# A change to a kernel

A Trainium2 kernel in Tile. Each change is traced through the code before it is run; then its result is given, and at the end why.

## The inputs

From the reference program:

~~~python
D_MODEL = 1024
BATCH = 1
SEQ = 1024
DEPTH = 2
CTX_LEN = 256
GRID_W = 64
D_BRANCH = D_MODEL // 2
N_EVEN = (DEPTH + 1) // 2
N_ODD = DEPTH // 2
POOL_WINDOWS = (2, 4, 8, 16)
POOL_GROUP = D_BRANCH // len(POOL_WINDOWS)
SHORT_CONV_W = 3
RWKV_HEAD = 64
RWKV_HEADS = D_BRANCH // RWKV_HEAD
D_DECAY_LORA = 32
D_AAA_LORA = 32
D_GATE_LORA = 96
CONF_CONV_W = 31
EVEN_IN = 6 * D_BRANCH
ODD_IN = 8 * D_BRANCH
NORM_EPS = 1e-6
LNX_EPS = 64e-5
CONF_LN_EPS = 1e-5
_first_inputs = first_inputs
_narrow_inputs = first_inputs
DEPTH_2 = 1
N_ATT_HEADS = 8
ATT_HEAD_DIM = 64
ATT_WIDTH = N_ATT_HEADS * ATT_HEAD_DIM
KV_LATENT = 128
IDX_HEADS = 4
IDX_DIM = 64
TOPK_MAX = 256
Q_BLOCK = 128
N_MLP_GROUPS = 8
MLP_GROUP_DIM = 64
MLP_WIDTH = N_MLP_GROUPS * MLP_GROUP_DIM
CHUNK = 128
MIX_WIDTH = ATT_WIDTH + MLP_WIDTH
D_FF = 2816
DEEPNORM_ALPHA = float((2 * DEPTH_2) ** 0.25)
DEEPNORM_BETA = float((8 * DEPTH_2) ** -0.25)
LN_EPS = 1e-5
_first_inputs_2 = second_inputs
def setup_inputs(seed=0):
    out = dict(first_inputs(seed))
    for name, value in second_inputs(seed + 1).items():
        if name != "x":
            out[name + "_2"] = value
    return out
def setup_inputs(seed=0):
    import zlib
    import numpy as np
    out = dict(_drawn_inputs(seed))
    spreads = {}
    factors = {'kv_norm_g_2': 2.745}
    for name, (base, spread) in spreads.items():
        noise = np.random.default_rng([zlib.crc32(name.encode()), seed]).standard_normal(out[name].shape)
        drawn = base * np.exp(spread * noise) if base else spread * noise
        out[name] = __import__('jax').numpy.asarray(drawn.astype(out[name].dtype))
    for name, factor in factors.items():
        out[name] = (out[name] * factor).astype(out[name].dtype)
    return out
~~~

## The kernel

This version passes the check below. Parts that the changes do not touch are left out, as marked.

~~~python
import math
import numpy as np
from contextlib import contextmanager, ExitStack
import concourse.bass as bass
import concourse.tile as tile
from concourse import mybir
from concourse.masks import make_identity
F32=mybir.dt.float32; F32R=mybir.dt.float32r; I32=mybir.dt.int32
AF=mybir.ActivationFunctionType; ALU=mybir.AluOpType
PSUM=bass.MemoryType.PSUM
AX=mybir.AxisListType.X
class K:
    def __init__(s, tc, es):
        s.tc=tc; s.nc=tc.nc; s.es=es
        s.cp=es.enter_context(tc.tile_pool(name="const",bufs=1))
        s.sp=es.enter_context(tc.tile_pool(name="small",bufs=4))
# ... lines 17 to 20 left out
    def weights(s, raw, hl, **kw):
        s.n+=1
        old=(getattr(s,'wp',None),getattr(s,'nraw',0),getattr(s,'nhl',0))
        with s.tc.tile_pool(name="w%d"%s.n,bufs=1,**kw) as s.wp:
            s.nraw=raw; s.nhl=hl
            yield
        s.wp,s.nraw,s.nhl=old
    @contextmanager
    def psum(s, **tags):
        s.n+=1
        with s.tc.tile_pool(name="psum%d"%s.n,bufs=1,space=PSUM) as s.pp:
            s.ptags=tags
            yield
# ... lines 34 to 39 stand in the diff
        shp=list(ap.shape); hp,nh=(s.wp,s.nhl) if pool is None else (pool,1)
        raw=s.wp.tile([128,1024],F32,tag="raw",bufs=s.nraw,name="raw%d"%s.n)
        hi=hp.tile([128,1024],F32R,tag="hi" if pool is None else "hi%d"%s.n,bufs=nh,name="hi%d"%s.n)
        lo=hp.tile([128,1024],F32R,tag="lo" if pool is None else "lo%d"%s.n,bufs=nh,name="lo%d"%s.n)
        n=int(np.prod(shp[1:]))
        nc.sync.dma_start(raw[:,:n],ap if len(shp)==2 else ap.rearrange("p a b -> p (a b)"))
        nc.scalar.copy(hi[:,:n],raw[:,:n])
        nc.vector.tensor_tensor(lo[:,:n],raw[:,:n],hi[:,:n],op=ALU.subtract)
        return hi,lo
    def mm3(s,ps,lt,rt,start,stop):
        t=s.nc.tensor
        t.matmul(ps,lt[1],rt[0],start=start,stop=False)
        t.matmul(ps,lt[0],rt[1],start=False,stop=False)
        t.matmul(ps,lt[0],rt[0],start=False,stop=stop)
# ... lines 54 to 89 left out
def rows(k,pool,drams,nm):
    r=[]
    for j,d in enumerate(drams):
        t=pool.tile([128,d.shape[1]],F32,name="%s_%d"%(nm,j)); k.nc.sync.dma_start(t,d.broadcast_to([128,d.shape[1]])); r.append(t)
# ... lines 94 to 102 left out
def inv_counts(L):
    t=np.arange(L); r=[]
    for w in (2,4,8,16):
        lo=np.clip(t-w//2,0,L); hi=np.clip(t-w//2+w,0,L); r.append(np.float32(1)/(hi-lo).astype(np.float32))
# ... lines 107 to 124 left out
def host1(d):
# ... lines 126 to 130 left out
    h['g1']=c4(d['g1'][0]); h['g2']=d['g2'][0]
# ... lines 132 to 137 left out
    v['r_k']=fm(d['r_k'][0].reshape(-1))
# ... lines 139 to 141 left out
def host1b(d):
# ... lines 143 to 146 left out
    h['wa2z']=z; h['g2']=d['g2'][0]; h['id32']=np.eye(32,dtype=np.float32).reshape(1,1024)
# ... lines 148 to 170 left out
class Ada:
# ... lines 172 to 181 left out
    def rows(s,j):
        k=s.k; nc=k.nc
        acc=[k.ps("a"),k.ps("a")]
        for kk in range(8):
            W=k.w(s.w[128*kk:128*kk+128,1024*j:1024*j+1024])
            for q in (1,0):
                for e in range(2):
                    nc.tensor.matmul(acc[e][0:4],s.c4[:,kk],W[q][:,512*e:512*e+512],start=kk==0 and q==1,stop=kk==7 and q==0)
# ... lines 190 to 195 left out
    def feat(s,j,dst,norm=None):
# ... lines 197 to 200 left out
        if norm is None: nc.vector.tensor_copy(dst,t3)
        else: nc.vector.scalar_tensor_tensor(dst,t3,1.0,norm.unsqueeze(2).broadcast_to([128,8,2]),op0=ALU.add,op1=ALU.mult)
# ... lines 203 to 209 left out
def rms_T(k, pool, srcs, G, B, c, eps, hT=None, col0=0, dst=None):
    nc=k.nc; n=len(srcs); xs=[]
    for ap in srcs:
# ... lines 213 to 218 left out
        xs.append(x)
    N=128*n
    for kk in range(8):
        p=k.ps("b"); k.n+=1
        for t in range(n): nc.tensor.transpose(p[:,128*t:128*t+128],xs[t][:,128*kk:128*kk+128],k.ident)
        tmp=pool.tile([128,384],F32,tag="mod",bufs=2,name="mod%d"%k.n)
        nc.scalar.activation(tmp[:,:N],p[:,:N],AF.Identity,scale=G[:,kk,c:c+1],bias=B[:,kk,c:c+1])
        if dst is not None:
            s=pool.tile([128,2,384],F32R,tag="hls",bufs=1,name="hls%d"%k.n)
            nc.vector.tensor_copy(s[:,0,:N],tmp[:,:N]); nc.vector.tensor_tensor(s[:,1,:N],tmp[:,:N],s[:,0,:N],op=ALU.subtract)
            nc.sync.dma_start(dst[:,kk],s.bitcast(F32)[:,:,:N]); continue
        nc.vector.tensor_copy(hT[0][:,kk,col0:col0+N],tmp[:,:N])
        nc.vector.tensor_tensor(hT[1][:,kk,col0:col0+N],tmp[:,:N],hT[0][:,kk,col0:col0+N],op=ALU.subtract)
def layer0(k, I, es, x1d, xc1d, gd, adao, xh):
    nc=k.nc; tc=k.tc; V=k.vec
    AP=es.enter_context(tc.tile_pool(name="l0a",bufs=1)); Y=es.enter_context(tc.tile_pool(name="l0y",bufs=1)); N=es.enter_context(tc.tile_pool(name="l0n",bufs=2))
    G=AP.tile([128,8,2],F32,name="adaGe"); B=AP.tile([128,8,2],F32,name="adaBe")
    with k.weights(7,6,side="right"):
        ae=Ada(k,AP,I['cc'],I['ada_we'],I['ada_be'],"e"); ae.feat(0,B); ae.feat(1,G,V('norm_e'))
    eh=ExitStack(); P=eh.enter_context(tc.tile_pool(name="l0h",bufs=1,side="right")); T=eh.enter_context(tc.tile_pool(name="l0t",bufs=2,side="right"))
    gates=[(P if c else Y).tile([128,1024],F32,name="gate%d"%c) for c in range(2)]
    pw=P.tile([128,4,128],F32,name="poolw"); nc.sync.dma_start(pw,I['pool_w'])
    inv={}
    for nm,L in (('x',64),('c',256)):
        inv[nm]=P.tile([128,4,L],F32,name="inv"+nm); nc.sync.dma_start(inv[nm].rearrange("p a b -> p (a b)"),I['inv_'+nm].broadcast_to([128,4*L]))
    def nxt(tt):
        q,a=tt[0]; o=a if q=='c' else 256+a
        rms_T(k,N,[(xc1d if q=='c' else x1d)[a:a+128] for q,a in tt],adao[0],adao[1],1 if q=='c' else 0,1e-6,dst=xh[:,:,:,o:o+128*len(tt)])
    chunks=[[('c',0,256),('x',0,384)],[('x',384,320),('x',704,320)]]
    for ci,subs in enumerate(chunks):
        hT=[P.tile([128,8,640],F32R,tag="h%d"%j,name="h%d_%d"%(j,ci)) for j in range(2)]
        yT=[Y.tile([128,8,640],F32R,tag="y%d"%j,name="y%d_%d"%(j,ci)) for j in range(2)]
# ... lines 251 to 258 left out
        for i in range(4):
# ... lines 260 to 263 left out
            if ci==0 and i==3: ao.feat(1,adao[0],V('norm_o'))
# ... lines 265 to 268 left out
            for j in (0,1,4,2,3,5):
                w=k.w(I['in_e'][4*j+i]); c0=0
                for si,(q,s0,n) in enumerate(subs):
                    L=256 if q=='c' else 64; nl=n//L
                    lin=lambda ap: ap.rearrange("p (a b) -> p a b",b=L)
                    p=k.ps("f"); k.n+=1; nm="%d"%k.n
                    for kk in range(8):
                        k.mm3(p[:,:n],[w_[:,128*kk:128*kk+128] for w_ in w],[h[:,kk,c0:c0+n] for h in hT],kk==0,kk==7)
                    pl=lin(p[:,:n])
                    if j==0:
                        U=T.tile([128,nl,L+16],F32,tag="U",name="U"+nm)
                        nc.gpsimd.memset(U[:,:,0:8],0.0); nc.gpsimd.memset(U[:,:,8+L:16+L],0.0)
                        nc.scalar.copy(U[:,:,8:8+L],pl)
                        cur=U; W_=L+16; s=1
                        while s<(2<<i):
                            k.n+=1
                            nx=T.tile([128,nl,L+16],F32,tag="U2",name="U2_%d"%k.n)
                            nc.vector.tensor_tensor(nx[:,:,:W_-s],cur[:,:,:W_-s],cur[:,:,s:W_],op=ALU.add)
                            cur=nx; W_-=s; s*=2
                        o=8-(1<<i)
                        pd=T.tile([128,nl,L],F32,tag="pd",name="pd"+nm)
                        nc.vector.tensor_tensor(pd,cur[:,:,o:o+L],inv[q][:,i:i+1,:].broadcast_to([128,nl,L]),op=ALU.mult)
                        nc.vector.tensor_tensor(pd,pd,U[:,:,8:8+L],op=ALU.subtract)
                        st['pd',si]=pd
                    elif j==1:
# ... lines 294 to 297 left out
                        nc.vector.scalar_tensor_tensor(sz[:,:n],p2[:,:n],V('pool_scale')[:,i:i+1],sz[:,:n],op0=ALU.mult,op1=ALU.mult)
# ... lines 299 to 302 left out
                    elif j==2:
# ... lines 304 to 307 left out
                        sw=V('sconv')[:,3*i:3*i+3]
# ... lines 309 to 320 left out
        for half in range(2):
            W=[k.w(I['out_e'][half,j]) for j in range(4)]
            cs=slice(512*half,512*half+512)
            for ti,(q,a) in enumerate(tt):
                k.n+=1
                xr=N.tile([128,512],F32,tag="xr",name="xr%d"%k.n); nc.sync.dma_start(xr,src(q,a)[:,cs])
                p=k.ps("f")
                for kk in range(8):
                    k.mm3(p,[y[:,kk,128*ti:128*ti+128] for y in yT],[w_[:,512*(kk%2):512*(kk%2)+512] for w_ in W[kk//2]],kk==0,kk==7)
                t=N.tile([128,512],F32,tag="xo",name="xo%d"%k.n)
                nc.vector.tensor_tensor(t,p,gates[1 if q=='c' else 0][:,cs],op=ALU.mult)
                nc.gpsimd.tensor_tensor(t,t,xr,op=ALU.add)
                nc.sync.dma_start((xc1d if q=='c' else x1d)[a:a+128,cs],t)
# ... lines 334 to 362 stand in the diff
        k=s.k; nc=k.nc; k.n+=1
        z=s.F.tile([128,258],F32,tag=s.tag,bufs=2,name="%s_%d"%(s.tag,k.n))
        nc.scalar.copy(z[:,1:257],p)
        if c<2: nc.gpsimd.memset(z[:,0:1],0.0)
        else: nc.gpsimd.tensor_scalar(z[:,0:1],s.prev[:,256:257],1.0,1.0,op0=ALU.mult,op1=ALU.mult); nc.gpsimd.tensor_scalar(s.prev[:,257:258],z[:,1:2],1.0,1.0,op0=ALU.mult,op1=ALU.mult); s.out(c-1,s.prev)
        s.prev=z
        if c in (0,4): nc.gpsimd.memset(z[:,257:258],0.0); s.last=(c,z)
    def flush(s):
        if s.last: s.out(*s.last); s.last=None
    def out(s,c,z):
        k=s.k; nc=k.nc; k.n+=1
        n=s.F.tile([128,256],F32,tag="nb"+s.tag[-1] if s.tag[0]=='u' else "nb",bufs=1,name="nb%d"%k.n)
        nc.vector.tensor_tensor(n,z[:,0:256],z[:,2:258],op=ALU.add)
        s.fn(c,z[:,1:257],n)
def lora(k,I,es,xh,lwd,sgd):
    nc=k.nc; V=k.vec
    F=es.enter_context(k.tc.tile_pool(name="lo",bufs=1,side="right"))
    om=F.tile([128,24],F32,name="omu"); hm=F.tile([128,24],F32,name="hmu")
    nc.vector.tensor_scalar(om,V('mu'),-1.0,1.0,op0=ALU.mult,op1=ALU.add)
    nc.vector.tensor_scalar(hm,V('mu'),0.5,None,op0=ALU.mult)
    wa=[None]+[F.tile([128,4,128],F32,name="wa%d"%j) for j in (1,2)]; g1=[None]+[F.tile([128,4,96],F32,name="g1_%d"%j) for j in (1,2)]
# ... lines 384 to 389 left out
    def done(i):
        def f(c,z,n):
# ... lines 392 to 394 left out
            t=F.tile([128,256],F32,tag="lw",bufs=2,name="lw%d"%k.n)
            p=k.ps("a")[:,:256]
            for j in range(4):
                for e in range(2): nc.tensor.matmul(p,wa[1+e][:,j],got[c,j][e],start=j==0 and e==0,stop=j==3 and e==1)
            nc.scalar.activation(t[0:64],p[0:64],AF.Tanh); nc.scalar.copy(t[64:128],p[64:128])
            nc.sync.dma_start(lwd[:,256*c:256*c+256],t)
            if c:
                p=k.ps("a")[:96,:256]; t=F.tile([96,256],F32,tag="sgl",bufs=2,name="sgl%d"%k.n)
                for j in range(4):
                    for e in range(2): nc.tensor.matmul(p,g1[1+e][:,j],got[c,j][e],start=j==0 and e==0,stop=j==3 and e==1)
                nc.scalar.activation(t,p,AF.Sigmoid); nc.sync.dma_start(sgd[:,256*c-256:256*c],t)
        return f
    sh=[Shift(k,F,"uz%d"%i,done(i)) for i in range(4)]
    def sink(b,c,p):
# ... lines 409 to 418 stand in the diff
    BO=P.tile([128,2],F32,name="BO"); nc.gpsimd.memset(BO,0.0); nc.gpsimd.memset(BO[0:64,0:1],1.0); nc.gpsimd.memset(BO[64:128,1:2],1.0)
    E2=P.tile([2,128],F32,name="E2"); nc.sync.dma_start(E2,I['e2'])
    BD=P.tile([128,128],F32,name="BD"); nc.gpsimd.memset(BD,0.0)
    for h in range(2): nc.gpsimd.memset(BD[64*h:64*h+64,64*h:64*h+64],1.0)
# ... lines 423 to 433 stand in the diff
            nc.scalar.activation(q,y,AF.Square,scale=V('k_k')[:,i:i+1])
            p=k.ps("f")
            for a in range(2): nc.tensor.matmul(p[:,2*a:2*a+2],q[:,128*a:128*a+128],BO,start=True,stop=True)
            ss=k.sp.tile([128,4],F32,tag="kss",name="kss"+nm); rn=k.sp.tile([128,4],F32,tag="krn",name="krn"+nm); tm=k.sp.tile([128,4],F32,tag="ktm",name="ktm"+nm)
            nc.vector.tensor_scalar(ss,p[:,:4],1e-30,None,op0=ALU.max)
            g=nc.gpsimd
            g.tensor_tensor(rn,ss,k.mhalf.broadcast_to([128,4]),op=ALU.pow)
# ... lines 441 to 449 stand in the diff
            nc.scalar.copy(rT,p[:2,:256])
            p=k.ps("f")[:,:256]
            nc.tensor.matmul(p,E2,rT,start=True,stop=True)
            nc.vector.scalar_tensor_tensor(t[:,1],t[:,0],V('k_k')[:,i:i+1],p,op0=ALU.mult,op1=ALU.mult)
# ... lines 454 to 468 stand in the diff
        def sink(b,c,p):
            cs=slice(256*c-256,256*c); k.n+=1
# ... lines 471 to 478 stand in the diff
        for a in range(1,16):
            for o in (a,-a):
                n=64*(16-a); s0=max(0,64*o); d0=max(0,-64*o)
                nc.vector.scalar_tensor_tensor(acc[:,d0:d0+n],H[:,s0:s0+n],cw[:,15+o:16+o],acc[:,d0:d0+n],op0=ALU.mult,op1=ALU.add)
            if a%4==0: yield
        nc.sync.dma_start(S['C'][i],acc)
    def silu(p,dst):
# ... lines 486 to 491 stand in the diff
            c=F.tile([128,4,256],F32,tag="big",bufs=2,name="cin%d"%t)
            cc,cz=c[:,:,0:128],c[:,:,128:256]
            nc.sync.dma_start(cc,f3(S['Call'])); nc.sync.dma_start(cz,f3(S['zdall']))
            p=k.ps("f")
            for i in range(4): nc.tensor.transpose(p[:,128*i:128*i+128],cc[:,i],ident)
            st=k.sp.tile([128,6],F32,tag="cst",name="cst%d"%t); mv=k.sp.tile([128,2],F32,tag="cmv",name="cmv%d"%t)
            nc.vector.bn_stats(st,p); nc.vector.bn_aggr(mv,st)
            rs=k.rstd(mv[:,1:2],1e-5)
            nc.vector.tensor_scalar(cc,p.rearrange("p (a b) -> p a b",a=4),mv[:,0:1],rs,op0=ALU.subtract,op1=ALU.mult)
            p=k.ps("f")
            for i in range(4): nc.tensor.transpose(p[:,128*i:128*i+128],cc[:,i],ident)
            for i in range(4): nc.vector.tensor_scalar(cc[:,i],p[:,128*i:128*i+128],V('conf_g')[:,i:i+1],V('conf_lb')[:,i:i+1],op0=ALU.mult,op1=ALU.add)
            nc.gpsimd.tensor_tensor(cz,cz,cc,op=ALU.mult)
            nc.scalar.activation(cc,cc,AF.Sigmoid)
            nc.gpsimd.tensor_tensor(cz,cz,cc,op=ALU.mult)
            nc.sync.dma_start(f3(S['yd']),cz)
            yield
    w0h=P.tile([128,8],F32,name="w0h"); a0h=P.tile([128,8],F32,name="a0h"); omka=P.tile([128,4],F32,name="omka")
    nc.vector.tensor_scalar(w0h,V('w0'),0.5,None,op0=ALU.mult); nc.vector.tensor_scalar(a0h,V('a0'),0.5,None,op0=ALU.mult)
    nc.vector.tensor_scalar(omka,V('k_a'),-1.0,1.0,op0=ALU.mult,op1=ALU.add)
    ones=P.tile([128,64],F32,name="rones"); nc.gpsimd.memset(ones,1.0)
    MK=[]; RM=[]
    for d in range(2):
        m=P.tile([128,2,64],F32,name="MK%d"%d)
# ... lines 516 to 520 left out
        MK.append(m)
        r=P.tile([128,4,64],F32,name="RM%d"%d); nc.gpsimd.memset(r,1.0); nc.gpsimd.memset(r[:,:,0:1] if d==0 else r[:,:,63:64],0.0); RM.append(r)
    NZ=2
    Z=[[P.tile([128,4,128],F32,name="Z%d_%d"%(j,h)) for h in range(2)] for j in range(NZ)]
# ... lines 525 to 527 left out
    SI=[P.tile([128,2,64],F32,name="SI%d"%j) for j in range(NS)]
    for j in range(NS):
        nc.vector.tensor_copy(SI[j][64:128,0],ident[64:128,64:128]); nc.vector.tensor_copy(SI[j][0:64,1],ident[0:64,0:64])
    TU=[[P.tile([128,4,64],F32,name="TU%d_%d"%(d,j)) for j in range(2)] for d in range(2)]
    for d in range(2):
        for j in range(2):
            for h in range(2):
                f,s=d,1-d
                nc.gpsimd.memset(TU[d][j][64*h+32*s:64*h+32*s+32,:,32*f:32*f+32],0.0)
    cnt={'z':0,'si':0,'tu':0}
    H=[slice(0,64),slice(64,128)]
    gmem=lambda d,g: g if d==0 else [0,4,3,2,1][g]
    W2={}
    def s1(u,i,d,g):
        gm=gmem(d,g); c0=256*gm; isx=gm>0; nm="%d_%d"%(u,g)
        if g==0: W2[u]=T.tile([128,2,128],F32,tag="W2",bufs=1,name="W2_%d"%u); nc.sync.dma_start(W2[u],I['wa2z'][:,d,:,128*i:128*i+128])
        ld=T.tile([128,3,256],F32,tag="ld",name="ld"+nm); nl=3 if isx else 2
# ... lines 545 to 551 stand in the diff
        nc.scalar.activation(tw,p[:,0:256],AF.Tanh,scale=0.5,bias=w0h[:,q]); nc.scalar.activation(ta,p[:,256:512],AF.Tanh,scale=0.5,bias=a0h[:,q])
        nc.gpsimd.tensor_scalar(tw,tw,CDEC/2,CDEC/2,op0=ALU.mult,op1=ALU.add)
        L=T.tile([128,256],F32,tag="L",name="L"+nm)
        rm=RM[d].rearrange("p a b -> p (a b)")
        if d==0: nc.vector.tensor_tensor_scan(L,rm,tw,0.0,op0=ALU.mult,op1=ALU.add)
        else: nc.vector.tensor_tensor_scan(L[:,::-1],rm[:,::-1],tw[:,::-1],0.0,op0=ALU.mult,op1=ALU.add)
        L3=L.rearrange("p (a b) -> p a b",b=64)
        Pp=T.tile([128,4,65],F32,tag="Pp",name="Pp"+nm); Pi=L3
        pt,pv,one,pc=(slice(1,65),slice(0,64),slice(0,1),slice(64,65)) if d==0 else (slice(0,64),slice(1,65),slice(64,65),slice(0,1))
        nc.gpsimd.memset(Pp[:,:,one],1.0)
        nc.scalar.activation(Pp[:,:,pt],L3,AF.Exp,scale=-1.0); nc.scalar.activation(L3,L3,AF.Exp)
        r3=lambda t: t.rearrange("p (a b) -> p a b",b=64)
        R=T.tile([128,4,9,64],F32,tag="R1",bufs=2,name="R"+nm)
# ... lines 565 to 568 left out
        nc.gpsimd.tensor_scalar(ka,ta,V('k_a')[:,i:i+1],omka[:,i:i+1],op0=ALU.mult,op1=ALU.add)
# ... lines 570 to 579 left out
        ps=[k.ps("a") for h in range(2)]; p4=[p.rearrange("p (a b c) -> p a b c",a=4,b=2) for p in ps]
# ... lines 581 to 583 left out
        ps=[k.ps("a") for h in range(2)]; p3=[p[:,:256].rearrange("p (a b) -> p a b",a=4) for p in ps]
# ... lines 585 to 590 left out
        PC=T.tile([128,4,1],F32,tag="PC",bufs=LAG+4,name="PC"+nm); nc.gpsimd.tensor_scalar(PC,Pp[:,:,pc],1.0,1.0,op0=ALU.mult,op1=ALU.mult)
        n=9 if isx else 5
        nc.sync.dma_start(S['rec'][u%3][:,4*g:4*g+4,:n],R[:,:,:n])
        return PC
    def elim(u,d):
        rec=S['rec'][u%3]; el=S['el'][u%2]
# ... lines 597 to 602 left out
        for e,nm,(ja,jb) in ((nc.vector,"V",(NCUT,32) if d==0 else (0,32-NCUT)),(nc.gpsimd,"P",(0,NCUT) if d==0 else (32-NCUT,32))):
            U=T.tile([80,32,jb-ja],F32,tag="elU"+nm,bufs=1,name="elU%s%d"%(nm,u)); t_=T.tile([80,256 if nm=="P" else 128],F32,tag="elT"+nm,bufs=1,name="elT%s%d"%(nm,u))
# ... lines 605 to 614 left out
            Us.append((ja,jb,U))
        W=T.tile([80,32,32],F32,tag="elM",bufs=1,name="elW%d"%u)
        for ja,jb,U in Us: nc.scalar.copy(W[:,ja:jb],U.rearrange("p a b -> p b a"))
        wr(el[:,1],W,0,32)
    def s2(u,i,d,g,PC):
        bt="b%d"%((5*u+g)%2)
        gm=gmem(d,g); c0=256*gm; isx=gm>0; nm="%d_%d"%(u,g); el=S['el'][u%2]; n=9 if isx else 5
        R=T.tile([128,4,9,64],F32,tag="R2",bufs=2,name="Q"+nm); nc.sync.dma_start(R[:,:,:n],S['rec'][u%3][:,4*g:4*g+4,:n])
        vv=T.tile([128,256],F32,tag="ldv",bufs=4,name="ldv"+nm); nc.sync.dma_start(vv,S['v'][i][:,c0:c0+256])
# ... lines 624 to 626 left out
        p=k.ps(bt); p3=p[:,:256].rearrange("p (a b) -> p a b",a=4)
        for c in range(4):
            for h in range(2): nc.tensor.matmul(p3[H[1-h],c],vv[H[h],64*c:64*c+64],ident[H[h],H[h]],start=True,stop=True)
        vs=[slice(64,128),slice(0,64)]; ks=[slice(0,64),slice(64,128)]
        nc.scalar.copy(z[0][H[1],:,vs[0]],p3[H[1]]); nc.scalar.copy(z[1][H[0],:,vs[1]],p3[H[0]])
        Fr=T.tile([128,4,128],F32,tag="F",name="F"+nm)
        p=k.ps(bt); p3=p[:,:256].rearrange("p (a b) -> p a b",a=4)
# ... lines 634 to 636 left out
        p=k.ps(bt); p3=p[:,:256].rearrange("p (a b) -> p a b",a=4)
# ... lines 638 to 642 left out
        p=k.ps(bt); p3=p[:,:128].rearrange("p (a b) -> p a b",a=4)
# ... lines 644 to 646 left out
        p=k.ps(bt); p3=p[:,:128].rearrange("p (a b) -> p a b",a=4)
# ... lines 648 to 650 left out
        p=k.ps(bt); p3=p.rearrange("p (a b) -> p a b",a=4)
# ... lines 652 to 656 left out
        for h in range(2):
            q=T.tile([128,4,2,64],F32,tag="Q%d"%h,name="Q%d_%s"%(h,nm)); Q.append(q)
            p=k.ps(bt); p4=p.rearrange("p (a b c) -> p a b c",a=4,b=2); m=2 if isx else 1
# ... lines 660 to 666 left out
            for h in range(2): nc.gpsimd.memset(si[H[h],h],0.0)
        po=k.ps("o")
        if isx:
            po3=po[:,:256].rearrange("p (a b) -> p a b",a=4)
        ps=po[:,256:]
        for m,c in enumerate(range(4) if d==0 else range(3,-1,-1)):
            si=SI[cnt['si']%NS]; nx=SI[(cnt['si']+1)%NS]; cnt['si']+=1
            if not (g==4 and m==3):
                p=ps[:,64*m:64*m+64]
                for h in range(2): nc.tensor.matmul(p[H[h]],Q[h][:,c,0],si[:,h],start=True,stop=True)
                for h in range(2): nc.vector.scalar_tensor_tensor(nx[H[h],h],si[H[h],h],PC[H[h],c],p[H[h]],op0=ALU.mult,op1=ALU.add)
            if isx:
                for h in range(2): nc.tensor.matmul(po3[H[h],c],si[:,h],Q[h][:,c,1],start=True,stop=True)
        if isx:
            D=S['ok'][i%2][gm-1]
            if d==0:
                O=T.tile([128,2,256],F32,tag="Or",bufs=1,name="O"+nm)[:,0]
                nc.scalar.copy(O,po[:,:256])
                nc.sync.dma_start(D[:,0],O); nc.sync.dma_start(D[:,1].rearrange("p (a b) -> p a b",b=64),R[:,:,KD])
            else:
# ... lines 687 to 699 stand in the diff
        mu=k.sp.tile([128,4],F32,tag="hmu",name="hmu"+nm); vr=k.sp.tile([128,4],F32,tag="hvr",name="hvr"+nm)
        nc.vector.tensor_reduce(mu,p3,axis=AX,op=ALU.add)
        nc.vector.tensor_scalar(mu,mu,1.0/64,None,op0=ALU.mult)
        dd=T.tile([128,4,64],F32,tag="fd",bufs=1,name="fd"+nm); sq=T.tile([128,4,64],F32,tag="fy",name="fsq"+nm)
        nc.vector.tensor_tensor(dd,p3,bc(mu.unsqueeze(2),[128,4,64]),op=ALU.subtract)
        nc.scalar.activation(sq,dd,AF.Square)
        nc.vector.tensor_reduce(vr,sq,axis=AX,op=ALU.add)
        rs=k.rstd(vr,64e-5,4,1.0/64)
        nc.vector.tensor_tensor(dd,dd,bc(rs.unsqueeze(2),[128,4,64]),op=ALU.mult)
        p=k.ps(bt)
# ... lines 710 to 726 stand in the diff
        if n<40: u,g=divmod(n,5); i,d=u//2,u%2
        with tc.high_priority(offset=PRIO):
            if n>=LAG:
                fn=s2(*pend.pop(0))
                if late: late()
                late=fn
# ... lines 733 to 739 stand in the diff
    es.close()
def layer1c(k,I,S,X,hT,gd,x1d):
    nc=k.nc; tc=k.tc
    with tc.tile_pool(name="oc",bufs=1) as P, tc.tile_pool(name="oct",bufs=2) as T, k.weights(3,5):
        fg,gate=rows(k,P,[I['final_g'],gd],"fg")
        for ch in range(2):
            y=[P.tile([128,8,512],F32R,tag="yo%d"%j,name="yo%d_%d"%(j,ch)) for j in range(2)]
            for b in range(8):
                r=T.tile([128,512],F32,tag="yr",name="yr%d_%d"%(ch,b))
                nc.sync.dma_start(r,S['yc' if b<4 else 'yd'][b%4][:,512*ch:512*ch+512])
                k.split(y[0][:,b],y[1][:,b],r)
            for t in range(4*ch,4*ch+4): nc.sync.dma_start(X[t],x1d[128*t:128*t+128])
            for half in range(2):
                W=[k.w(I['out_o'][half,j]) for j in range(4)]; cs=slice(512*half,512*half+512)
                for t in range(4*ch,4*ch+4):
                    p=k.ps("mm"); ts=slice(128*(t-4*ch),128*(t-4*ch)+128); k.n+=1
                    for kk in range(8): k.mm3(p,[a[:,kk,ts] for a in y],[w_[:,512*(kk%2):512*(kk%2)+512] for w_ in W[kk//2]],kk==0,kk==7)
                    g=T.tile([128,512],F32,tag="og",name="og%d"%k.n)
                    nc.vector.tensor_tensor(g,p,gate[:,cs],op=ALU.mult)
                    nc.gpsimd.tensor_tensor(X[t][:,cs],X[t][:,cs],g,op=ALU.add)
# ... lines 760 to 767 left out
def ffn(k,X,hT,w1,w3,w2,gbd,tail):
    nc=k.nc; tc=k.tc
    with tc.tile_pool(name="ff",bufs=1) as P, tc.tile_pool(name="ffg",bufs=5) as gp, k.weights(3,5):
        gb=rows(k,P,gbd,"ffgb")
        f0=0
        for ci,n in enumerate(FCH):
            G=[]
            for f in range(f0,f0+n):
                a=k.w(w1[f]); b=k.w(w3[f])
                gh=gp.tile([128,1024],F32R,tag="gh",name="gh%d"%f); gl=gp.tile([128,1024],F32R,tag="gl",name="gl%d"%f)
                G.append((gh,gl))
                for h in range(2):
                    pa=k.ps("mm"); pb=k.ps("at")
                    for (W,p) in ((a,pa),(b,pb)):
                        for kk in range(8):
                            k.mm3(p,[w_[:,128*kk:128*kk+128] for w_ in W],[x[:,kk,512*h:512*h+512] for x in hT],kk==0,kk==7)
                    s=gp.tile([128,512],F32,tag="s",bufs=2,name="s%d_%d"%(f,h))
# ... lines 785 to 788 left out
            last=ci==len(FCH)-1; W={}
            def wload(half): W[half]=[k.w(w2[ci][half][:,512*j:512*min(j+2,n)]) for j in range(0,n,2)]
            def half_(t,half):
                p=k.ps("mm")
                for j in range(n):
                    k.mm3(p,[g[:,128*t:128*t+128] for g in G[j]],[w_[:,512*(j%2):512*(j%2)+512] for w_ in W[half][j//2]],j==0,j==n-1)
                xs=X[t][:,512*half:512*half+512]
                nc.vector.scalar_tensor_tensor(xs,xs,ALPHA if ci==0 else 1.0,p,op0=ALU.mult,op1=ALU.add)
# ... lines 797 to 812 left out
def mixer(k,I,S,hT,eh,ex,x3d,gbd):
    nc=k.nc; tc=k.tc; ident=k.ident
    M={}
    es=ExitStack(); es.enter_context(k.weights(2,4)); TK=es.enter_context(tc.tile_pool(name="mxk",bufs=1));
    for b in range(8): M[b]=TK.tile([128,128*(b+1)],F32,name="madd%d"%b)
    cnT=TK.tile([128,1024],F32,name="cnT")
    ea=ExitStack(); T=ea.enter_context(tc.tile_pool(name="mxt",bufs=2,side="right")); P=ea.enter_context(tc.tile_pool(name="mxp",bufs=1,side="right"))
    def proj(ap,m,fn):
        w=k.w(ap); m8=m
        for hf in range(2):
            p=k.ps("mm")
            for kk in range(8): k.mm3(p[:m],[w_[:,m*kk:m*kk+m] for w_ in w],[x[:,kk,512*hf:512*hf+512] for x in hT],kk==0,kk==7)
            fn(p[:m],slice(512*hf,512*hf+512))
    qi=P.tile([128,2,1024],F32,name="qiT"); ki=P.tile([128,1024],F32,name="kiT"); wr=P.tile([68,1024],F32,name="wiT")
    def kiw(p,cs):
        nc.scalar.copy(ki[0:64,cs],p[0:64]); nc.vector.tensor_copy(wr[64:68,cs],p[64:68])
        nc.sync.dma_start(ki[64:128,cs],ki[0:64,cs])
    proj(I['w_kw'],68,kiw)
    wi=P.tile([128,8,4],F32,name="wi")
# ... lines 832 to 834 left out
    for j in range(2): proj(I['w_qi'][j],128,lambda p,cs: nc.scalar.copy(qi[:,j,cs],p))
    cT=T.tile([128,1024],F32,tag="cT",bufs=1,name="cT")
    proj(I['w_c'],128,lambda p,cs: nc.scalar.copy(cT[:,cs],p))
# ... lines 838 to 871 left out
    def count(b,x,lo):
        n=128*(b+1); s=st[b]; act=b in ACT_BLOCKS; e=nc.gpsimd if act else nc.vector
        for bit in range(15,-1,-1):
# ... lines 875 to 877 left out
            yield
# ... lines 879 to 885 left out
                e.tensor_tensor(s['T'][:,lo:lo+1],s['c'],s['a'],op=ALU.add)
    def select(b):
        n=128*(b+1); s=st[b]; a=M[b]; h16=a.bitcast(U16)
        hi,lo=h16[:,1::2],h16[:,0::2]
        yield from count(b,hi,0)
        d=TK.tile([128,1024],F32,tag="dsel",name="dsel%d"%b)
        nc.vector.tensor_scalar(d[:,:n],hi,s['T'][:,0:1],1.0,op0=ALU.subtract,op1=ALU.min)
        nc.vector.scalar_tensor_tensor(a,d[:,:n],65537.0,lo,op0=ALU.mult,op1=ALU.add)
        yield from count(b,a,1)
# ... lines 895 to 900 left out
        yield
# ... lines 902 to 907 left out
    P2=es.enter_context(tc.tile_pool(name="m2l",bufs=1)); T2=es.enter_context(tc.tile_pool(name="m2m",bufs=2))
    wk=P2.tile([128,512],F32,name="wuk"); nc.sync.dma_start(wk,I['w_uk']); wv=P2.tile([128,512],F32,name="wuv"); nc.sync.dma_start(wv,I['w_uv'])
    ea=ExitStack(); T=ea.enter_context(tc.tile_pool(name="mxu",bufs=2,side="right")); P=ea.enter_context(tc.tile_pool(name="mxv",bufs=1,side="right"))
    def spill(dst,f):
        def g(p,cs):
            k.n+=1
            t=T.tile([128,512],F32,tag="spl",bufs=2,name="spl%d"%k.n)
            f(t,p); nc.sync.dma_start(dst[:,cs],t)
        return g
    for j in range(4): proj(I['w_u'][j],128,spill(S['u'][j],lambda t,p: nc.scalar.activation(t,p,AF.Gelu_apprx_tanh)))
    ws=P.tile([128,8,128],F32,name="wsT"); nc.sync.dma_start(ws,I['wsT'])
    nc.gpsimd.affine_select(ws,ws,pattern=[[0,8],[1,128]],compare_op=ALU.is_ge,fill=0.0,base=0,channel_multiplier=-1)
    bsb=P.tile([128,4,128],F32,name="bsb")
    for h in range(2): nc.sync.dma_start(bsb[64*h:64*h+64],I['bs'][h:h+1].broadcast_to([64,4,128]))
    on=P.tile([128,64],F32,name="gon"); nc.gpsimd.memset(on,1.0)
# ... lines 923 to 925 left out
    W=[k.w(I['w_v'][j]) for j in range(4)]
    for t in range(8):
        ts=slice(128*t,128*t+128); nm="%d"%t
        p=k.ps("mm")
        for kk in range(8): k.mm3(p,[x[:,kk,ts] for x in hT],[w_[:,512*(kk%2):512*(kk%2)+512] for w_ in W[kk//2]],kk==0,kk==7)
# ... lines 931 to 938 left out
        u=T.tile([128,4,128],F32,tag="gu",name="guu"+nm); nc.sync.dma_start(u,S['u'][:,:,ts].rearrange("a p b -> p a b"))
# ... lines 940 to 942 left out
        nc.sync.dma_start(S['gm'][:,:,ts].rearrange("a p b -> p a b"),o)
    for j in range(4): proj(I['w_q'][j],128,spill(S['q'][j],lambda t,p: nc.scalar.activation(t,p,AF.Copy,scale=0.125)))
    for bs in TKG:
        gens=[select(b) for b in bs]
        while gens: gens=[g for g in gens if next(g,1) is None]
    ea.close(); eh.close()
    P=ex.enter_context(tc.tile_pool(name="Xq",bufs=1,side="right"))
    X=[P.tile([128,1024],F32,name="X%d"%t) for t in range(8)]
    P=es.enter_context(tc.tile_pool(name="m2",bufs=1,side="right")); T=es.enter_context(tc.tile_pool(name="m2t",bufs=2,side="right"))
    kT=P.tile([128,4,1024],F32,name="kT"); VT=P.tile([128,8,512],F32,name="VT")
# ... lines 953 to 959 left out
    gb=rows(k,P,gbd,"ln2")
    def att(b):
        n=128*(b+1); nm="%d"%b
        q=T.tile([128,4,128],F32,tag="q",name="qb"+nm); nc.sync.dma_start(q,S['q'][:,:,128*b:128*b+128].rearrange("a p b -> p a b"))
        mb=M[b]
        po=k.ps("pv"); po3=po.rearrange("p (a b) -> p a b",a=4)
        for h in range(8):
            r=slice(64*(h%2),64*(h%2)+64); hn="%d_%d"%(b,h)
# ... lines 968 to 983 left out
        at=[T.tile([128,4,128],F32R,tag="at%d"%j,bufs=NEAR,name="att%d_%d"%(j,b)) for j in range(2)]
        k.split(at[0],at[1],po3)
        return at
    def proj_out(b,at):
        for half in range(2):
            p=k.ps("mm"); cs=slice(512*half,512*half+512)
            for kk in range(4): k.mm3(p,[a[:,kk] for a in at],[w_[:,512*(kk%2):512*(kk%2)+512] for w_ in WO[half][kk//2]],kk==0,kk==3)
            nc.vector.tensor_tensor(X[b][:,cs],X[b][:,cs],p,op=ALU.add)
        ln_rows(k,X[b],gb,1e-5)
    ats=[att(b) for b in range(NEAR)]
    W=[[k.w(I['w_out'][half,2+j]) for j in range(2)] for half in range(2)]
    for t in range(8):
        r=T2.tile([128,4,128],F32,tag="gmr",bufs=2,name="gmr%d"%t); nc.sync.dma_start(r,S['gm'][:,:,128*t:128*t+128].rearrange("a p b -> p a b"))
        gm=[T2.tile([128,4,128],F32R,tag="gm%d"%j,name="gm%d_%d"%(j,t)) for j in range(2)]
        k.split(gm[0],gm[1],r)
        nc.sync.dma_start(X[t],x3d[128*t:128*t+128])
        for half in range(2):
            p=k.ps("mm"); cs=slice(512*half,512*half+512)
            for kk in range(4): k.mm3(p,[a[:,kk] for a in gm],[w_[:,512*(kk%2):512*(kk%2)+512] for w_ in W[half][kk//2]],kk==0,kk==3)
            nc.vector.scalar_tensor_tensor(X[t][:,cs],X[t][:,cs],float(2**0.25),p,op0=ALU.mult,op1=ALU.add)
# ... lines 1004 to 1006 left out
    es.close()
    return X
def program(tc,I,out,off):
    with ExitStack() as es:
        k=K(tc,es); setvec(k,I['vecs'],off); nc=tc.nc
        dp=es.enter_context(tc.tile_pool(name="dram",bufs=1,space=DRAM))
        dt=lambda n,*s: dp.tile(list(s),F32,name="d_"+n)
        x1d=dt('x1',1024,1024); xc1d=dt('xc1',256,1024); x3d=dt('x3',1024,1024); gd=[dt('g%d'%j,2,1024) for j in range(2)]
        S={n:dt(n,4,128,1024) for n in ('yc','yd','q','u','gm')}
        S['kkr']=[dt('kkr%d'%i,128,3,1280) for i in range(4)]; S['v']=[dt('v%d'%i,128,1280) for i in range(4)]
        S['Call']=dt('C',4,128,1024); S['zdall']=dt('zd',4,128,1024); zc=[dt('zc%d'%i,128,1024) for i in range(4)]
        S['C']=[S['Call'][i] for i in range(4)]; S['zd']=[S['zdall'][i] for i in range(4)]; S['zc']=zc
        S['rec']=[dt('rec%d'%j,128,20,9,64) for j in range(3)]; S['ok']=[[dt('ok%d%d'%(j,g),128,2,256) for g in range(4)] for j in range(2)]
        xh=dp.tile([128,8,2,1280],F32,name='d_xh'); lwd=dt('lw',128,1280); sgd=dt('sg',96,1024)
# ... lines 1021 to 1027 stand in the diff
                layer0(k,I,e0,x1d,xc1d,gd,adao,xh)
                lora(k,I,e1,xh,lwd,sgd)
        layer1(k,I,S,xh,lwd,sgd)
        xt=lambda p: [p.tile([128,1024],F32,name="X%d"%t) for t in range(8)]
        ht=lambda p: [p.tile([128,8,1024],F32R,name="hT%d"%j) for j in range(2)]
        if 1:
            eh=ExitStack(); hT=ht(eh.enter_context(tc.tile_pool(name="hTp",bufs=1,side="right")))
            with tc.tile_pool(name="Xp",bufs=1) as xp:
                X=xt(xp)
                layer1c(k,I,S,X,hT,gd[1][0:1],x1d)
                def tail(t):
                    nc.sync.dma_start(x3d[128*t:128*t+128],X[t]); k.to_feat(X[t],hT,t)
                ffn(k,X,hT,I['f1_w1'],I['f1_w3'],[I['f1_w2_%d'%c] for c in range(len(FCH))],[I['ln1_g'],I['ln1_b']],tail)
            ex=ExitStack(); X=mixer(k,I,S,hT,eh,ex,x3d,[I['ln2_g'],I['ln2_b']])
            with tc.tile_pool(name="hTq",bufs=1) as hp:
# ... lines 1043 to 1053 left out
def kernel(**inputs):
    import concourse.bacc as _bacc
    from concourse.bass_utils import run_bass_kernel_spmd as _run
# ... lines 1057 to 1061 left out
    I={n: nc.dram_tensor("in_"+n,a.shape,mybir.dt.from_np(a.dtype),kind="ExternalInput").ap() for n,a in h.items()}
# ... lines 1063 to 1067 left out
~~~

## The check

Each version is built for the chip and then run in the instruction-level simulator with its race detector on. The run must end, and the outputs must be finite and agree with the reference within bounds. A version can fail by a data race, a semaphore race, a deadlock, NaN or inf, wrong values, a read of memory that it has not written, or a refusal by the build. The simulator fills memory that was never written with NaN and refuses most reads of bytes that still belong to an earlier tile. Tile gives a tile its slot at its first write; tiles of one tag take their slots in the order in which the code first writes them, while other ready work may be reordered; a deadlock over slots is found when the kernel is built.

## Change 1, to the kernel above

~~~diff
--- before.py
+++ after.py
@@ -34,6 +34,7 @@
     def ps(s,tag):
         s.n+=1; tag={'mm':'f','at':'a','tr':'b','pv':'o'}.get(tag,tag)
         if tag=='b': tag='b%d'%s.nb; s.nb^=1
+        if tag=='l': tag='f'
         return s.pp.tile([128,512],F32,tag=tag,bufs=s.ptags[tag],name="ps%d"%s.n)
     def w(s,ap,pool=None):
         nc=s.nc; s.n+=1
@@ -334,29 +335,29 @@
                 if ci==1 and half==1 and ti in (2,4): nxt(tt[:3] if ti==2 else tt[3:])
 NCUT=28
 LAG=9
-HEAD=5
-NX=6
+HEAD=1.5
+NST=63
+NX=4
 PRIO=3000
 EPRIO=2000
 CDEC=math.exp(-0.5)
 U0,R0,K0,V0,ZC0,P10,P20,ZD0=(4*j for j in range(8))
 A0,T0,AR0,RS0,AR1,KD=0,2,4,5,7,8
 def bc(ap,shape): return ap.broadcast_to(shape)
-def job(k,I,F,xh,blocks,chunks,sink,skip=None,pool=None,nx=NX):
+def job(k,I,F,xh,blocks,chunks,sink,skip=None,pool=None):
     nc=k.nc
     W=[k.w(I['in_o'][b],pool) for b in blocks]
     for c in chunks:
-        xs=[]
+        live=[b for b in range(len(W)) if (b,c)!=skip]
+        ps={b: k.ps("f")[:,:256] for b in live}
         for q in range(4):
             k.n+=1
-            x=F.tile([128,2,2,256],F32,tag="xq",bufs=nx,name="xq%d"%k.n); nc.sync.dma_start(x,xh[:,2*q:2*q+2,:,256*c:256*c+256]); xs.append(x.bitcast(F32R))
-        for b in range(len(W)):
-            p=None
-            if (b,c)!=skip:
-                p=k.ps("f")[:,:256]
-                for kk in range(8): k.mm3(p,[w_[:,128*kk:128*kk+128] for w_ in W[b]],[xs[kk//2][:,kk%2,e] for e in range(2)],kk==0,kk==7)
-            sink(b,c,p)
-            yield
+            x=F.tile([128,2,2,256],F32,tag="xq",bufs=NX,name="xq%d"%k.n); nc.sync.dma_start(x,xh[:,2*q:2*q+2,:,256*c:256*c+256]); x=x.bitcast(F32R)
+            for b in live:
+                for j in range(2):
+                    kk=2*q+j; k.mm3(ps[b],[w_[:,128*kk:128*kk+128] for w_ in W[b]],[x[:,j,e] for e in range(2)],kk==0,kk==7)
+        for b in range(len(W)): sink(b,c,ps.get(b))
+        yield
 class Shift:
     def __init__(s,k,F,tag,fn): s.k=k; s.F=F; s.tag=tag; s.fn=fn; s.prev=None; s.last=None
     def put(s,c,p):
@@ -409,10 +410,10 @@
         sh[b].put(c,p)
         if b==3:
             for q in sh: q.flush()
-    for _ in job(k,I,F,xh,[U0+i for i in range(4)],range(5),sink,pool=F,nx=4): pass
+    for _ in job(k,I,F,xh,[U0+i for i in range(4)],range(5),sink,pool=F): pass
 def layer1(k,I,S,xh,lwd,sgd):
     nc=k.nc; tc=k.tc; V=k.vec; es=ExitStack(); ident=k.ident
-    es.enter_context(k.weights(1,4)); F=es.enter_context(tc.tile_pool(name="rkf",bufs=1)); P=es.enter_context(tc.tile_pool(name="rk",bufs=1)); T=es.enter_context(tc.tile_pool(name="rkt",bufs=2))
+    es.enter_context(k.weights(2,4)); F=es.enter_context(tc.tile_pool(name="rkf",bufs=1)); P=es.enter_context(tc.tile_pool(name="rk",bufs=1)); T=es.enter_context(tc.tile_pool(name="rkt",bufs=2))
     om=P.tile([128,24],F32,name="om"); hm=P.tile([128,24],F32,name="hm")
     nc.vector.tensor_scalar(om,V('mu'),-1.0,1.0,op0=ALU.mult,op1=ALU.add)
     nc.vector.tensor_scalar(hm,V('mu'),0.5,None,op0=ALU.mult)
@@ -423,11 +424,12 @@
     def kvr(i):
         KR,SV=S['kkr'][i],S['v'][i]; cur={}
         def y3(c):
-            if c not in cur: k.n+=1; cur[c]=F.tile([128,3,256],F32,tag="y3",name="y3_%d"%k.n)
+            if c not in cur: k.n+=1; cur[c]=F.tile([128,3,256],F32,tag="y3",bufs=2,name="y3_%d"%k.n)
             return cur[c]
         def mix(y,z,n,m):
             nc.scalar.activation(y,z,AF.Identity,scale=om[:,4*m+i:4*m+i+1])
             nc.vector.scalar_tensor_tensor(y,n,hm[:,4*m+i:4*m+i+1],y,op0=ALU.mult,op1=ALU.add)
+        pend=[]
         def fk(c,z,n):
             t=y3(c); y=t[:,0]; mix(y,z,n,1); nm="%d_%d"%(i,c)
             q=F.tile([128,256],F32,tag="kq",name="kq"+nm)
@@ -441,9 +443,9 @@
             g.tensor_tensor(tm,rn,rn,op=ALU.mult); g.tensor_tensor(tm,tm,ss,op=ALU.mult)
             g.tensor_scalar(tm,tm,-0.5,1.5,op0=ALU.mult,op1=ALU.add); g.tensor_tensor(rn,rn,tm,op=ALU.mult)
             g.tensor_scalar(rn,rn,1e12,1.0,op0=ALU.min,op1=ALU.mult)
-            cur['rn']=rn
+            cur['rn',c]=rn
         def norm(c):
-            t=y3(c); rn=cur['rn']; nm="%d_%d"%(i,c)
+            t=y3(c); rn=cur['rn',c]; nm="%d_%d"%(i,c)
             rT=F.tile([2,256],F32,tag="rT",name="rT"+nm)
             p=k.ps("f")
             for a in range(2): nc.tensor.transpose(p[:2,128*a:128*a+128],rn[:,2*a:2*a+2],ident)
@@ -454,15 +456,19 @@
         def fv(c,z,n):
             y=F.tile([128,256],F32,tag="yv",name="yv%d_%d"%(i,c)); mix(y,z,n,2)
             nc.sync.dma_start(SV[:,256*c:256*c+256],y)
-            if c==0: norm(c); nc.sync.dma_start(KR[:,0:2,0:256],cur[c][:,0:2])
+            if c==0: pend.append((0,2))
         def fr(c,z,n):
-            norm(c); t=y3(c); mix(t[:,2],z,n,0)
-            nc.sync.dma_start(KR[:,:,256*c:256*c+256],t)
+            mix(y3(c)[:,2],z,n,0); pend.append((c,3))
+        def fin():
+            while pend:
+                c,n=pend.pop(0); norm(c); nc.sync.dma_start(KR[:,:n,256*c:256*c+256],cur[c][:,:n])
         sh=[Shift(k,F,"zk",fk),Shift(k,F,"zv",fv),Shift(k,F,"zr",fr)]
         def sink(b,c,p):
+            if b==0: fin()
             if p is not None: sh[b].put(c,p)
             if b==2:
                 for q in sh: q.flush()
+                if c==4: fin()
         return job(k,I,F,xh,[K0+i,V0+i,R0+i],range(5),sink,skip=(2,0))
     def conf(i):
         H=F.tile([128,1024],F32,tag="big",bufs=2,name="H%d"%i); st={}
@@ -471,8 +477,8 @@
             if b==0:
                 st['sg']=F.tile([128,256],F32,tag="sg",name="sg%d"%k.n); nc.scalar.activation(st['sg'],p,AF.Sigmoid)
             elif b==1: nc.vector.tensor_tensor(H[:,cs],p,st['sg'],op=ALU.mult)
-            else: silu(p,S['zc' if b==2 else 'zd'][i][:,cs])
-        yield from job(k,I,F,xh,[P20+i,P10+i,ZC0+i,ZD0+i],range(1,5),sink)
+            else: silu(p,S['zc'][i][:,cs])
+        yield from job(k,I,F,xh,[P20+i,P10+i,ZC0+i],range(1,5),sink)
         acc=F.tile([128,1024],F32,tag="big",bufs=2,name="C%d"%i)
         cw=V('conf_w')[:,31*i:31*i+31]
         nc.vector.tensor_scalar(acc,H,cw[:,15:16],V('conf_b')[:,i:i+1],op0=ALU.mult,op1=ALU.add)
@@ -486,6 +492,7 @@
         k.n+=1
         s=F.tile([128,256],F32,tag="sz",name="sz%d"%k.n)
         nc.scalar.activation(s,p,AF.Sigmoid); nc.vector.tensor_tensor(s,p,s,op=ALU.mult); nc.sync.dma_start(dst,s)
+    def zd(i0,n): yield from job(k,I,F,xh,[ZD0+i for i in range(i0,i0+n)],range(1,5),lambda b,c,p: silu(p,S['zd'][i0+b][:,256*c-256:256*c]))
     def cln():
         for t in range(8):
             ts=slice(128*t,128*t+128); f3=lambda d: d[:,:,ts].rearrange("a p b -> p a b")
@@ -545,7 +552,7 @@
         nc.sync.dma_start(ld[:,:nl],S['kkr'][i][:,:nl,c0:c0+256])
         lk,lkk,lr=ld[:,0],ld[:,1],ld[:,2]
         lw=T.tile([128,256],F32,tag="lwc",bufs=1,name="lwc"+nm); nc.sync.dma_start(lw,lwd[:,c0:c0+256])
-        p=k.ps("l")
+        p=k.ps("b%d"%((5*u+g-LAG+1)%2))
         for j in range(2): nc.tensor.matmul(p[:,256*j:256*j+256],W2[u][:,j],lw,start=True,stop=True)
         tw=T.tile([128,256],F32,tag="tw",name="tw"+nm); ta=T.tile([128,256],F32,tag="ta",name="ta"+nm)
         q=slice(4*d+i,4*d+i+1)
@@ -687,13 +694,18 @@
                 O=T.tile([128,2,256],F32,tag="Or",bufs=1,name="O"+nm); nc.sync.dma_start(O,D)
                 nc.vector.tensor_tensor(O[:,0],po[:,:256],O[:,0],op=ALU.add)
                 nc.gpsimd.tensor_tensor(O[:,1].rearrange("p (a b) -> p a b",b=64),O[:,1].rearrange("p (a b) -> p a b",b=64),R[:,:,KD],op=ALU.add)
-                return lambda: finish("l",i,gm-1,O[:,0],O[:,1],vv)
+                return lambda: finish("o",i,gm-1,O[:,0],O[:,1],vv)
     def finish(bt,i,hf,O,KS,vv):
         cs=slice(256*hf,256*hf+256); nm="%d_%d"%(i,hf)
         rz=T.tile([128,2,256],F32,tag="frz",bufs=1,name="frz"+nm)
         nc.sync.dma_start(rz[:,0],S['kkr'][i][:,2,256+256*hf:512+256*hf]); nc.sync.dma_start(rz[:,1],S['zc'][i][:,cs])
         sg=T.tile([96,256],F32,tag="fsg",bufs=1,name="fsg"+nm); nc.sync.dma_start(sg,sgd[:,cs])
         g2=T.tile([96,128],F32,tag="fg2",bufs=1,name="fg2"+nm); nc.sync.dma_start(g2,I['g2'][:,128*i:128*i+128])
+        nc.vector.scalar_tensor_tensor(KS,KS,V('r_k')[:,i:i+1],rz[:,0],op0=ALU.mult,op1=ALU.mult)
+        p=k.ps(bt); nc.tensor.matmul(p[:,:256],BD,KS,start=True,stop=True)
+        nc.vector.tensor_tensor(vv,p[:,:256],vv,op=ALU.mult)
+        p=k.ps(bt); nc.tensor.matmul(p[:,:256],g2,sg,start=True,stop=True)
+        nc.vector.tensor_tensor(rz[:,1],p[:,:256],rz[:,1],op=ALU.mult)
         p=k.ps(bt)
         for t in range(2): nc.tensor.transpose(p[:,128*t:128*t+128],O[:,128*t:128*t+128],ident)
         p3=p[:,:256].rearrange("p (a b) -> p a b",b=64)
@@ -710,17 +722,12 @@
         for t in range(2): nc.tensor.transpose(p[:,128*t:128*t+128],dd[:,2*t:2*t+2].rearrange("p a b -> p (a b)"),ident)
         y=T.tile([128,256],F32,tag="fy",name="fy"+nm)
         nc.scalar.activation(y,p[:,:256],AF.Identity,scale=V('lnx_g')[:,i:i+1],bias=V('lnx_b')[:,i:i+1])
-        nc.vector.scalar_tensor_tensor(KS,KS,V('r_k')[:,i:i+1],rz[:,0],op0=ALU.mult,op1=ALU.mult)
-        p=k.ps(bt); nc.tensor.matmul(p[:,:256],BD,KS,start=True,stop=True)
-        nc.vector.tensor_tensor(vv,p[:,:256],vv,op=ALU.mult)
         nc.gpsimd.tensor_tensor(y,y,vv,op=ALU.add)
-        p=k.ps(bt); nc.tensor.matmul(p[:,:256],g2,sg,start=True,stop=True)
-        nc.vector.tensor_tensor(y,p[:,:256],y,op=ALU.mult)
         nc.gpsimd.tensor_tensor(y,y,rz[:,1],op=ALU.mult)
         nc.sync.dma_start(S['yc'][i][:,cs],y)
     def run(*gs):
         for g in gs: yield from g
-    act=run(kvr(1),conf(0),kvr(2),conf(1),kvr(3),conf(2),conf(3),cln()); done=0
+    act=run(kvr(1),conf(0),kvr(2),conf(1),kvr(3),conf(2),conf(3),zd(0,2),zd(2,2),cln()); done=0
     for _ in kvr(0): pass
     pend=[]; late=None
     for n in range(40+LAG):
@@ -733,7 +740,7 @@
             if n<40: pend.append((u,i,d,g,s1(u,i,d,g)))
         if n<40 and g==4:
             with tc.high_priority(offset=EPRIO): elim(u,d)
-        due=HEAD*(n+1) if n<LAG else HEAD*LAG+(133-HEAD*LAG)*(n+1-LAG)/40
+        due=HEAD*(n+1) if n<LAG else HEAD*LAG+(NST-HEAD*LAG)*(n+1-LAG)/40
         while done<due: next(act,None); done+=1
     if late: late()
     for _ in act: pass
@@ -1021,7 +1028,7 @@
         S['cn']=dt('cn',128,1024); S['M']=[dt('M%d'%b,128,128*(b+1)) for b in range(8)]
         S['el']=[dt('el%d'%a,128,2,20,32) for a in range(2)]
         adao=[k.cp.tile([128,8,2],F32,name="adao%d"%j) for j in range(2)]
-        es.enter_context(k.psum(f=2,a=2,b0=1,b1=1,l=1,o=1))
+        es.enter_context(k.psum(f=3,a=2,b0=1,b1=1,o=1))
         with ExitStack() as e1:
             with ExitStack() as e0:
                 e0.enter_context(k.weights(3,4))
~~~

### Trace

1. The hunks in order, without judgement.
- `ps`: tag `l` maps to `f`.
- Constants: HEAD 5→1.5, new NST=63, NX 6→4. `job` opens one `f` tile per live block, walks q outside b, and yields once per chunk.
- `lora`: the `nx=4` argument goes. `layer1`: weights(1,4)→(2,4).
- `kvr`: tag `y3` gets 2 slots, `rn` is keyed by chunk, and `norm` plus the KR store move into `fin()` through `pend`.
- `conf`: three blocks; the ZD blocks move to the new `zd`.
- `s1`: its PSUM tile moves from `l` to `b0`/`b1`.
- `finish`: gets tag `o` instead of `l`, and the KS and gate products move to the front.
- `act` and `due`: new sequence and new pacing.
- PSUM pool: f=3,a=2,b0=1,b1=1,o=1.

2. PSUM space. 3+2+1+1+1 = 8 tiles of [128,512] F32, 2 KiB each, which is one bank each. The Trainium skill's PSUM page gives 8 banks per partition. It fits.

3. SBUF in layer1. `raw` gains 1024*4 = 4 KiB and `y3` gains 3*256*4 = 3 KiB. An `xq` tile is 2*2*256*4 = 4 KiB, and two fewer give back 8 KiB. The net is 1 KiB less, so space closes.

4. `job` in `lora` has four live blocks on three `f` slots. Can ps[3] ever get a slot? At q=0 the first writes go to ps[0], ps[1], ps[2], then ps[3] waits. ps[0] is freed by the scalar copy in `Shift.put`, after its q=3 matmuls. Those need x0..x3, and NX=4 holds all four without needing x0 released. The matmuls of b=0..2 for q=1..3 do not depend on ps[3] and may be reordered ahead of it. Then ps[0] is copied into z (two slots), ps[3] takes that bank, and x0..x3 are freed for the next chunk. No cycle appears in the printed lines, though it relies on reordering.

5. Accumulation with q outermost: each block has its own bank, with start only at kk==0 and stop at kk==7. `kk=2*q+j` covers 0..7 once. A start clears bits only in its own bank, so interleaved groups do not disturb each other.

6. `kvr` trips. Chunk 0: block 2 is skipped, `ps.get(2)` is None, and the flush runs fk(0), then fv(0), which appends (0,2). Chunk 1: at b==0 `fin()` runs norm(0), whose `f` tile is ordered behind three accumulators; these free through copies into z that do not read it. Chunk 2: fk(1), fv(1), fr(1) append (1,3). Chunk 3: norm(1), then fk(2). Chunk 4: norm(2), then chunks 3 and 4 are made, so y3(3) and y3(4) are both live in two slots, and the last `fin()` drains both. `krn` has four slots. Every `cur['rn',c]` is set by fk(c) before norm(c). This closes.

7. Pacing: is each DRAM read traced after its write? A kvr is 5 steps; a conf is 4 plus yields at a=4,8,12, so 7; zd is 4 twice; cln is 8. The total is 15+28+8+8 = 59, against NST=63. The old total was 45+76+8 = 129 against 133, the same excess of 4. kvr(1) ends at step 5, with done=6 after n=3, and is needed at n=10. kvr(2) ends at 17; due after n=19 is 13.5+49.5*11/40 = 27.1. kvr(3) ends at 29; due after n=29 is 39.5. For `zc`, conf(2) writes by step 33 and its first `finish` is at n=36, with due 46.9 after n=35. conf(3) ends its zc at 40, needed at n=46. `cln` follows both zd jobs. All writes precede.

8. `s1` bank. At trip n, s2(n-9) uses parity (n-9)%2 and s1(n) uses (n-8)%2, the bank of s2(n-10), already traced, and of s2(n-8), traced next. The s1 tile is read by two Tanh activations and freed. Its matmuls need only W2 and lwd. No printed line makes those activations wait for the later s2.

9. `finish` on tag `o`. Trip n traces `fn=s2(*pend.pop(0))` first and `if late: late()` after it. Take u=1 (d=1). At n=15, s2 for g=1 writes O(1) and returns a lambda. At n=16, s2 for g=2 is traced, then the lambda finish(1).
- In s2(g=2), `po=k.ps("o")` is first written by its state and output matmuls. It is freed only after `nc.vector.tensor_tensor(O[:,0],po[:,:256],O[:,0],op=ALU.add)`, which uses O(2).
- O(2) is `T.tile([128,2,256],F32,tag="Or",bufs=1,...)`, first written by `nc.sync.dma_start(O,D)`. With one slot, that write needs O(1) released.
- O(1) is captured as `O[:,0],O[:,1]` and is read in finish(1) by the KS product and by the transposes of O.

10. Can finish(1) complete without po(2)? Its first PSUM tile is now `p=k.ps(bt)` with bt="o", for the BD matmul. Tag `o` has one slot, and first writes follow code order, so this tile comes after po(2). The transposes of O use yet another `o` tile behind that one. Thus finish(1) needs po(2) freed, po(2) needs O(2), O(2) needs O(1) freed, and O(1) needs finish(1). The cycle is closed.

11. Does reordering break the cycle? po(2) cannot be overtaken by a later tile of the same tag, and O(2) cannot share the only `Or` slot. If po(2) were not yet written, finish(1) still could not go first. Before the change `finish` used tag `l`, in `layer1` shared with s1 only, whose tile did not wait on O(2); finish(1) could then run ahead of O(2)'s load. The merge into `o` removes that way out.

12. Values in `finish`: the product order becomes (y+vv)*(g2·sg*rz), equal up to rounding. `rz[:,0]` is read before `rz[:,1]` is overwritten, and KS is rewritten before BD reads it. VectorE reads one PSUM operand at a time. Nothing wrong there.

13. Weighing: the accumulators, the pacing, the s1 bank and both spaces close. The cycle between the single `o` bank and the single `Or` slot exists on every schedule as soon as two consecutive d=1 groups with isx meet, first at n=16. It should be found while slots are assigned in the build, before any value is computed. The forecast is a deadlock.

Verdict before the run: it deadlocks (chance of passing: 4 in 100).

### Result

The version deadlocked.

~~~text
DeadlockException: Deadlock detected!
Tile fsg0_2_11976 (needed by I-11977, InstDMACopy from kernel.py::702) is waiting for a slot of tag 'fsg' of pool 'rkt' (bufs=1); all of that tag's slots are held by fsg0_3_11734.
Tile fg20_2_11978 (needed by I-11979, InstDMACopy from kernel.py::703) is waiting for a slot of tag 'fg2' of pool 'rkt' (bufs=1); all of that tag's slots are held by fg20_3_11736.
Tile frz0_2_11973 (needed by I-11974, InstDMACopy from kernel.py::701) is waiting for a slot of tag 'frz' of pool 'rkt' (bufs=1); all of that tag's slots are held by frz0_3_11731.
Tile ldv2_0_12533 (needed by I-12534, InstDMACopy from kernel.py::630) is waiting for a slot of tag 'ldv' of pool 'rkt' (bufs=4); all of that tag's slots are held by ldv1_1_11400, ldv1_2_11609, ldv1_3_11851, ldv1_4_12202.
Tile W2_4_13278 (needed by I-13279, InstDMACopy from kernel.py::550) is waiting for a slot of tag 'W2' of pool 'rkt' (bufs=1); all of that tag's slots are held by W2_3_11522.
Tile O1_2_11727 (needed by I-11728, InstDMACopy from kernel.py::694) is waiting for a slot of tag 'Or' of pool 'rkt' (bufs=1); all of that tag's slots are held by O1_1_11518.
Tile Q1_4_12200 (needed by I-12201, InstDMACopy from kernel.py::629) is waiting for a slot of tag 'R2' of pool 'rkt' (bufs=2); all of that tag's slots are held by Q1_2_11607, Q1_3_11849.
Tile ps1194_11739 (needed by I-11740, InstMatmult from kernel.py::705) is waiting for a slot of tag 'o' of pool 'psum1' (bufs=1); all of that tag's slots are held by ps1193_11702.
Tile lwc4_0_13282 (needed by I-13283, InstDMACopy from kernel.py::554) is waiting for a slot of tag 'lwc' of pool 'rkt' (bufs=1); all of that tag's slots are held by lwc3_4_12687.
Tile Pp4_1_13668 (needed by I-13669, InstMemset from kernel.py::568) is waiting for a slot of tag 'Pp' of pool 'rkt' (bufs=2); all of that tag's slots are held by Pp3_4_12699, Pp4_0_13294.
[cut]
~~~

## Trying a fix

Step 10 found this cycle. On the `Or` line, `O1_2_11727` waits for `O1_1_11518`; on the `o` line, `ps1194_11739`, the BD product of `finish`, waits for `ps1193_11702`, the `po` of `s2` for g=2. The finish has to be traced before that `s2`.

~~~diff
--- before.py
+++ after.py
@@ -735,7 +735,6 @@
         with tc.high_priority(offset=PRIO):
             if n>=LAG:
-                fn=s2(*pend.pop(0))
                 if late: late()
-                late=fn
+                late=s2(*pend.pop(0))
             if n<40: pend.append((u,i,d,g,s1(u,i,d,g)))
         if n<40 and g==4:
~~~

The tiles of `finish` now come after the previous `po`, whose release needs only the previous `O`, and before the next `po`. So `Or` is released without the next state product. Each `finish` stays in its trip, so the DRAM order and space totals hold. The main risk is a hidden cycle among the accumulators on `f` or the moved `s1` tile; steps 6 and 8 close both, and the space total of left-out tiles remains unseen. Chance of passing: 85 in 100.

The patched version passed the check.

The pass confirms that tracing `late()` before the next `s2` removes the deadlock; the patched version was not run on a chip. It cures the fault, and `finish` keeps tag `o`. It gives up the chance for the next `po` to start ahead of this finish's `o` tiles.

"has to be traced before" is false: a second `Or` slot also breaks this ring, for 2 KiB per partition. The printed lines do not show whether SBUF has the room. "needs only the previous `O`" is false: `po` also waits for its `scalar_tensor_tensor` reads.

## Why change 1 failed

The deciding rule, that tiles of one tag are first written in code order, comes from the stated check. A deferred `finish` on the single `o` slot therefore queues behind a `po` that cannot drain while `finish` holds the single `Or` slot.

In the passing kernel `Or` also had one slot, but `finish("l",...)` did not queue behind `po`.

On a chip. The build stops while the instructions are being ordered, so no program exists and nothing reaches a chip.

The trace in hindsight. The forecast of a deadlock was right. Steps 9 and 10 decided it and hold. The counts in steps 2, 3 and 7 (8 banks, 1 KiB less, 59 yields against 129 before) recount correctly.

Step 4, four `lora` accumulators on three `f` slots, rested on a free reordering of matmuls. The patched version keeps that arrangement and passed, so it builds and runs as step 4 expected. The accumulator order of step 6 and the `s1` bank of step 8 stand in it unchanged too. Step 11's claim that `l` was "shared with s1 only" holds for the printed lines; some are left out.

To carry over. When a deferred stage is moved onto a tag whose slots the next iteration's producer takes first, check whether that producer's release needs a slot of another tag whose slots are all held until the deferred stage is done.
